# A change to a kernel

A Trainium2 kernel in raw Bass. Each change is traced through the code before it is run; then its result is given, and at the end why.

## The inputs

From the reference program:

~~~python
D_MODEL = 1024
BATCH = 1
SEQ = 1024
DEPTH = 2
DEC_BATCH = 8
DEC_SEQ = 1
PAST_LEN = 2048
PAGE_SIZE = 128
N_A = (DEPTH + 1) // 2
N_B = DEPTH - N_A
A_HEADS = 4
A_INNER = D_MODEL
A_HDIM = A_INNER // A_HEADS
CONV_W = 4
A_CHUNK = 128
B_GROUPS = ((128, 1), (512, 4), (2048, 16))
N_GROUPS = len(B_GROUPS)
B_HEADS = 4
B_HDIM = D_MODEL // 8
B_WIDTH = B_HEADS * B_HDIM
B_BLOCK = 128
N_MEM = 256
M_HEADS = 4
M_HDIM = D_MODEL // 8
M_WIDTH = M_HEADS * M_HDIM
ROPE_THETA = 10000.0
EPS = 1e-6
A_IN = 3 * A_INNER + 2 * M_WIDTH
B_IN = N_GROUPS * B_WIDTH + B_WIDTH + 2 * M_WIDTH
KV_B = N_GROUPS * 2 * B_WIDTH
kernel_name = 'yoco_mlstm_dilated_attn_step'
~~~

The reference program's inputs, by name, type and shape:

~~~text
x_prompt: float32 [1, 1024, 1024]
x_sample: float32 [8, 1, 1024]
mem_prompt: float32 [1, 256, 1024]
state_conv: float32 [1, 8, 3, 1024]
state_C: float32 [1, 8, 4, 256, 256]
state_n: float32 [1, 8, 4, 256]
state_m: float32 [1, 8, 4]
cache_win0: float32 [8, 128, 2, 4, 128]
cache_win1: float32 [8, 512, 2, 4, 128]
cache_win2: float32 [8, 2048, 2, 4, 128]
cache_mem_kv: float32 [2, 8, 256, 2, 4, 128]
g_pre: float32 [2, 1024]
g_post: float32 [2, 1024]
w_in_a: float32 [1, 1024, 4096]
conv_w_a: float32 [1, 4, 1024]
conv_b_a: float32 [1, 1024]
w_q_a: float32 [1, 4, 256, 256]
w_k_a: float32 [1, 4, 256, 256]
w_v_a: float32 [1, 4, 256, 256]
w_if_a: float32 [1, 3072, 8]
b_if_a: float32 [1, 8]
g_hn_a: float32 [1, 1024]
skip_a: float32 [1, 1024]
w_out_a: float32 [1, 1536, 1024]
g_kv: float32 [1024]
w_kv_b: float32 [1024, 3072]
w_in_b: float32 [1, 1024, 3072]
w_out_b: float32 [1, 1024, 1024]
w_mkv: float32 [2, 1024, 1024]
~~~

## The kernel

This version passes the check below. Parts that the changes do not touch are left out, as marked.

~~~python
import itertools
from contextlib import ExitStack
import concourse.bass as bass
from concourse import mybir
F32 = mybir.dt.float32
BF16 = mybir.dt.bfloat16
ALU = mybir.AluOpType
ACT = mybir.ActivationFunctionType
AX = mybir.AxisListType
P = 128
T = 1024
NS = 8
W = T + NS
# ... lines 14 to 16 left out
H = 4
HP = H * NS
CH = 128
NCH = T // CH
NMEM = 256
# ... lines 22 to 24 left out
NEG = -1e30
ROW_STATE, ROW_CW, ROW_CB, ROW_GPRE, ROW_GPOST, ROW_GHN, ROW_SKIP, ROW_GKV, NROW = 0, 24, 28, 29, 31, 33, 34, 35, 36
C_ID, C_ONE, C_AVG_D, C_AVG_H, C_CAUSAL, C_SEL = 0, 128, 256, 384, 512, 640
# ... lines 28 to 31 left out
        self.sem, self.n = sem, 0
    def up(self, by=1):
        self.n += by
        return self.sem
def build(nc, a, o):
    with ExitStack() as ctx:
# ... lines 38 to 40 left out
        def sig(name):
            if name not in signals:
                signals[name] = Signal(ctx.enter_context(nc.semaphore(name)))
            return signals[name]
        HT = sb("HT", [P, KT * W])
        BIG = sb("BIG", [P, 24 * W])
        WT = 1040
        WK = sb("WK", [P, 8 * WT])
        SLOT = 1536
        NSLOT = 3
        RING = sb("RING", [P, NSLOT * SLOT])
        TRIG = sb("TRIG", [P, 2 * W])
        CST = sb("CST", [P, C_END])
        VEC = sb("VEC", [P, KT, NROW])
        XTRA = sb("XTRA", [P, NCH * 3 * CH])
# ... lines 56 to 59 left out
        SM = sb("SM", [P, 660])
        PS = ctx.enter_context(nc.psum_tensor("PS", [P, 8, 512], F32))
# ... lines 62 to 71 left out
        ident = CST[:, C_ID:C_ID + P]
# ... lines 73 to 87 left out
        SN, TMP32, WK32, NN32 = (XTRA[64:96, at:at + 256] for at in (768, 1024, 1280, 1536))
# ... lines 89 to 93 left out
        MPV = SM[0:H, 120:129]
# ... lines 95 to 97 left out
        CQ = SM[:, 228:292].rearrange("p (v i) -> p v i", v=2)
# ... lines 99 to 186 left out
        ITEM = {it["name"]: n for n, it in enumerate(items)}
        job_done = sig("job_done")
        job_read = {"act": sig("job_read_by_act"), "dve": sig("job_read_by_dve")}
        def slot_of(name):
            return 3 * (JOB[name] % 2)
# ... lines 192 to 197 left out
        def read_of(name):
            r, n = read_count(JOB[name])
            return job_read[r].sem, n
# ... lines 201 to 208 left out
        for n, it in enumerate(items):
# ... lines 210 to 219 left out
        def load_item(sp, name):
# ... lines 221 to 224 left out
            at = (n % NSLOT) * SLOT
# ... lines 226 to 233 left out
        def scale_item(pool, name):
# ... lines 235 to 237 left out
            at = (n % NSLOT) * SLOT
# ... lines 239 to 241 left out
        def ring(name):
            at = (ITEM[name] % NSLOT) * SLOT
# ... lines 244 to 266 left out
        def xt0(kt, lo=0, hi=W):
# ... lines 268 to 353 left out
        def stage0_act(act):
# ... lines 355 to 357 left out
            own = sig("xt_copied")
            own2 = sig("memkv_read")
            def memory_out(l):
                act.wait_ge(sig("memkv_steps").sem, KT * (l + 1))
                for nt in range(2):
                    at = 22 * W if l == 0 else 0
# ... lines 364 to 483 left out
        def stage1_act(act):
# ... lines 485 to 547 left out
            act.dma_start(o["conv_p"][0, 0], UR[0:3, :]).then_inc(sig("conv_saved").sem, 16)
            act.dma_start(o["conv_s"][0, :, 2, :], UR[3:11, :]).then_inc(sig("conv_saved").sem, 16)
            nc.scalar.activation(VS, tiles[:, 4:6, :, T:W], ACT.Copy).then_inc(sig("v_cols").up(), 1)
            act.wait_ge(job_done.sem, done("rows_s"))
            s = slot_of("rows_s")
            nc.scalar.activation(QKVN[:, 0:512], PS[0:HP, s, :], ACT.Copy)
            nc.scalar.activation(QKVN[:, 512:768], PS[0:HP, s + 1, 0:256], ACT.Copy).then_inc(job_read["act"].up(), 1)
# ... lines 555 to 557 left out
        def stage1_dve(dve):
            for j in range(8):
                dve.wait_ge(*read_of(f"u{j}"))
# ... lines 561 to 571 left out
                nc.vector.tensor_scalar(x[:, T:W], new, cw[3], vec(ROW_CB, j), ALU.mult, ALU.add).then_inc(step.up(), 1)
# ... lines 573 to 583 left out
            dve.wait_ge(*read_of("gates"))
            dve.wait_ge(sig("gate_act").sem, 3)
            nc.vector.memset(MPV[:, 0:1], 0.0)
            nc.vector.scalar_tensor_tensor(out=row(1), in0=row(1), scalar=0.0, in1=row(2), op0=ALU.min,
                                           op1=ALU.subtract).then_inc(step.up(), 1)
            dve.wait_ge(step.sem, step.n)
            nc.vector.tensor_copy(SM[0:H, 344:352], row(1, T, W)).then_inc(sig("sample_gates_ready").up(), 1)
            nc.vector.tensor_copy(SM[0:H, 352:360], row(0, T, W)).then_inc(sig("sample_gates_ready").up(), 1)
# ... lines 592 to 598 left out
            nc.vector.tensor_tensor(row(4, 0, T), row(0, 0, T), row(3, 0, T), ALU.subtract).then_inc(sig("a_rows_ready").up(), 1)
            dve.wait_ge(sig("a_rows_ready").sem, sig("a_rows_ready").n)
            for c in range(NCH):
                end = (c + 1) * CH
                nc.vector.tensor_tensor_scan(row(5, c * CH, end), ones[0:H, :], row(4, c * CH, end),
                                             MPV[:, c:c + 1], ALU.mult, ALU.max).then_inc(step.up(), 1)
                dve.wait_ge(step.sem, step.n)
                nc.vector.tensor_tensor(MPV[:, c + 1:c + 2], row(5, end - 1, end), row(3, end - 1, end),
                                        ALU.add).then_inc(step.up(), 1)
                dve.wait_ge(step.sem, step.n)
            m = row(5, 0, T).rearrange("h (c t) -> h c t", c=NCH)
            nc.vector.tensor_scalar(RR[:, :, 0, :], m, -1.0, None, ALU.mult).then_inc(step.up(), 1)
            dve.wait_ge(step.sem, step.n)
            mp = MPV[:, 0:NCH].unsqueeze(2).to_broadcast([H, NCH, CH])
            nc.vector.tensor_tensor(RR[:, :, 1, :], RR[:, :, 0, :], mp, ALU.add)
            nc.vector.tensor_tensor(
                RR[:, :, 2, :], RR[:, :, 0, :], row(3, 0, T).rearrange("h (c t) -> h c t", c=NCH), ALU.subtract).then_inc(sig("rows_ready").up(), 1)
        s_out = sig("outputs_stored")
        CV = 260
        CT = WK[:, 0:2 * H * CV].rearrange("p (h k n) -> p h k n", h=H, k=2)
        BS = WK[:, 2080:5152].rearrange("p (b h x t) -> p b h x t", b=3, h=H, x=2)
        VA = WK[:, 5152:5672].rearrange("p (b n) -> p b n", b=2)
        KW = WK[:, 5672:6184].rearrange("p (b n) -> p b n", b=2)
        DD = WK[:, 6184:6440].rearrange("p (b n) -> p b n", b=2)
# ... lines 623 to 630 stand in the diff
            return BIG[:, at:at + 2 * W].rearrange("p (k n) -> p k n", k=2)[:, :, c * CH:(c + 1) * CH]
        def stage2_sp(sp):
            sp.wait_ge(sig("rows_exp").sem, 1)
# ... lines 634 to 636 left out
            for c in range(NCH):
                if c >= 3:
                    sp.wait_ge(sig("ct_done").sem, H * (c - 2))
# ... lines 640 to 645 stand in the diff
                if c == 0:
                    pool.wait_ge(s_zero.sem, 7)
                row = BS[:, c % 3, :, 0, :]
                nc.gpsimd.tensor_tensor(row, row, causal.unsqueeze(1).to_broadcast([P, H, CH]),
                                        ALU.add).then_inc(sig("rows_masked").up(), 1)
        def stage2_pe(pe):
            pe.wait_ge(*read_of("o0_1"))
            pe.wait_ge(sig("rows_exp").sem, 1)
            for c in range(NCH):
                last = nc.tensor.transpose(PS[:, 5, c * H:(c + 1) * H], RR[:, c, 2, :], ident[0:H, 0:H])
            last.then_inc(sig("floor_turned").up(), 1)
            for n in range(NU + 2):
                if n < NU:
# ... lines 659 to 667 left out
                        pe.wait_ge(sig("kw_ready").sem, n - 1)
                    for kt in range(2):
                        nc.tensor.transpose(PS[:, 2 + n % 2, 256 + kt * P:256 + (kt + 1) * P], v[:, kt, :], ident)
# ... lines 671 to 676 stand in the diff
                    pe.wait_ge(sig("hn_ready").sem, w + 1)
                    for e in range(2):
                        last = nc.tensor.transpose(PS[:, 6 + e, 384:512], HN[:, w % 2, e * P:(e + 1) * P], ident)
                    last.then_inc(sig("h_turned").up(), 1)
                if 1 <= n <= NU:
# ... lines 682 to 689 left out
                    if c > 0:
                        for kt in range(2):
                            last = nc.tensor.matmul(out, QD[:, b, kt, :], CT[:, h, kt, 0:257],
# ... lines 693 to 695 left out
                    if u >= 1:
                        pe.wait_ge(sig("h_copied").sem, u)
                        pe.wait_ge(sig("ct_done").sem, u)
# ... lines 699 to 701 left out
                    last.then_inc(sig("update_done").up(), 1)
        def stage2_act(act):
            act.wait_ge(sig("floor_turned").sem, 1)
            nc.scalar.activation(FLOOR.rearrange("p c h -> p (c h)"), PS[:, 5, 0:NU],
# ... lines 706 to 711 stand in the diff
                    if n >= 2:
                        act.wait_ge(sig("update_done").sem, n - 1)
                    nc.scalar.activation(VA[:, b, 0:256], PS[:, 2 + b, 256:512], ACT.Copy).then_inc(sig("va_ready").up(), 1)
                if n >= 2:
                    w = n - 2
                    act.wait_ge(sig("h_turned").sem, w + 1)
                    nc.scalar.activation(qk_view(w % H, 0, w // H), PS[:, 6:8, 384:512],
                                         ACT.Copy).then_inc(sig("h_copied").up(), 1)
                if n < NU:
# ... lines 721 to 727 left out
                    nc.scalar.activation(KW[:, b, :], PS[:, 2 + b, 0:256], ACT.Copy,
                                         scale=DD[:, b, P - 1:P]).then_inc(sig("kw_ready").up(), 1)
                if 1 <= n <= NU:
# ... lines 731 to 734 left out
                    nc.scalar.activation(HN[:, u % 2, :], PS[:, 4 + u % 2, 0:256], ACT.Copy,
                                         scale=DEN[:, u % 2, 1:2]).then_inc(sig("hn_ready").up(), 1)
        def stage2_dve(dve):
# ... lines 738 to 741 left out
            dve.wait_ge(sig("conv_saved").sem, 32)
            for n in range(NU + 1):
                if n < NU:
                    c, h, b = n // H, n % H, n % 2
                    if h == 0:
                        dve.wait_ge(sig(f"rows{c % 3}_broadcast").sem, 16 * (c // 3 + 1))
                    if n >= 2:
                        dve.wait_ge(sig("num_done").sem, n - 1)
                    nc.vector.tensor_tensor(QD[:, b], qk_view(h, 0, c),
                                            BS[:, c % 3, h, 1, :].unsqueeze(1).to_broadcast([P, 2, CH]), ALU.mult)
                    dve.wait_ge(sig("scores_done").sem, n + 1)
# ... lines 753 to 758 stand in the diff
                    den, inv = PS[:, 4 + b, 256:257], DEN[:, b, 0:1]
                    dve.wait_ge(sig("num_done").sem, u + 1)
                    if u == 0:
                        dve.wait_ge(sig("floor_ready").sem, 1)
                    nc.vector.scalar_tensor_tensor(out=inv, in0=den, scalar=-1.0, in1=FLOOR[:, c, h:h + 1],
# ... lines 764 to 769 left out
                    nc.vector.reciprocal(DEN[:, b, 1:2], inv).then_inc(sig("den_ready").up(), 1)
                    dve.wait_ge(sig("update_done").sem, u + 1)
                    for kt in range(2):
                        new = PS[:, 6 + kt, 0:257]
                        if c == 0:
                            last = nc.vector.tensor_copy(CT[:, h, kt, 0:257], new)
                        else:
                            last = nc.vector.scalar_tensor_tensor(out=CT[:, h, kt, 0:257], in0=CT[:, h, kt, 0:257],
# ... lines 778 to 815 stand in the diff
            for name in ("o0_0", "o0_1", "zg0_0"):
                load_item(sp, name)
            sp.wait_ge(sig("sample_gates_ready").sem, 2)
            sp.dma_start(sg_d.rearrange("x h b -> h x b"), SM[0:H, 344:360].rearrange("h (x b) -> h x b", x=2))\
                .then_inc(sig("gates_saved").sem, 16)
            sp.wait_ge(sig("gates_saved").sem, 16)
            for x in range(2):
                sp.dma_start(SC32[:, 1 + x:2 + x], sg_d[x].rearrange("h (b a) -> (h b) a", a=1))\
                    .then_inc(sig("pair_inputs").sem, 16)
            for h in range(H):
                rows = slice(64 + h * NS, 64 + (h + 1) * NS)
# ... lines 827 to 862 stand in the diff
        def pair_scalars_sp(sp):
            sp.wait_ge(sig("pair_scalars").sem, 1)
            back = sig("pair_saved").sem
            sp.dma_start(qw_d[:, 0:256], QKVN[:, 0:256]).then_inc(back, 16)
            sp.dma_start(qw_d[:, 256:512], WK32).then_inc(back, 16)
# ... lines 868 to 908 stand in the diff
                c = CTP[:, buf, vt * 256:(vt + 1) * 256]
                last = nc.vector.scalar_tensor_tensor(out=c, in0=QWP[:, buf, 256:512], scalar=VS[:, vt, h, b:b + 1],
# ... lines 911 to 933 stand in the diff
        def average(pe, name, h, summed):
            pe.wait_ge(*slot_free(name))
            pe.wait_ge(sig(summed).sem, h + 1)
            for b in range(3):
                last = nc.tensor.matmul(PS[:, slot_of(name) + b, 0:SEG], avg_h,
                                        big(h * 6 + 2, b * SEG, (b + 1) * SEG), start=True, stop=True)
            last.then_inc(job_done.up(), 1)
        def stage3_pe(pe):
            for h in range(H):
                if h > 0:
                    pe_proj(pe, f"o{h}_0", ht)
# ... lines 945 to 950 stand in the diff
        def head3_pe(pe, h):
            if h == 0:
                average(pe, "mean3", 3, "values_summed")
            if h == 1:
                average(pe, "var3", 3, "squares_summed")
        def squares_act(act, h):
            act.wait_ge(*read_of(f"mean{h}"))
            nc.scalar.activation(BIG[:, (h * 6 + 2) * W:(h * 6 + 4) * W], hq(h),
                                 ACT.Square).then_inc(sig("squares").up(), 1)
        def root(act, h):
# ... lines 961 to 964 left out
            act.wait_ge(*read_of(f"var{h}"))
            nc.scalar.activation(wk(7), wk(7), ACT.Exp, scale=-0.5).then_inc(sig("head_root").up(), 1)
        def head3_act(act, h):
            if h == 0:
                squares_act(act, 3)
# ... lines 970 to 977 stand in the diff
                    pair_act(act, next(pairs))
            decay(2)
            for h in range(H):
# ... lines 981 to 986 stand in the diff
                        decay(2)
                    squares_act(act, h - 1)
                for e in range(2):
# ... lines 990 to 996 left out
        def stage3_dve(dve):
            def finish(h):
                dve.wait_ge(sig("head_root").sem, h + 1)
                dve.wait_ge(sig(f"xc_pair{h % 2}").sem, 32 * (h // 2 + 1))
                for e in range(2):
# ... lines 1002 to 1005 left out
                    nc.vector.scalar_tensor_tensor(out=x, in0=wk(2 * (h % 2) + e),
                                                   scalar=vec(ROW_SKIP, j), in1=x,
                                                   op0=ALU.mult, op1=ALU.add).then_inc(step.up(), 1)
                    dve.wait_ge(step.sem, step.n)
                dve.wait_ge(*read_of(f"zg{h}_1"))
                nc.vector.tensor_tensor(hq(h), hq(h), BIG[:, (h * 6 + 4) * W:(h * 6 + 6) * W],
                                        ALU.mult).then_inc(sig("y_ready").up(), 1)
            def sum_squares(h):
                dve.wait_ge(sig("squares").sem, h + 1)
                nc.vector.tensor_tensor(big(h * 6 + 2), big(h * 6 + 2), big(h * 6 + 3),
                                        ALU.add).then_inc(sig("squares_summed").up(), 1)
            def center(h):
                dve.wait_ge(job_done.sem, done(f"mean{h}"))
                for e in range(2):
                    last = nc.vector.tensor_tensor(seg3(big(h * 6 + e)), seg3(big(h * 6 + e)), slot3(f"mean{h}"),
# ... lines 1021 to 1028 stand in the diff
                for i in range(4):
                    pair_dve(dve, h * NS + i)
                if h > 0:
                    center(h - 1)
# ... lines 1033 to 1039 left out
                c1, c2 = (COEF[:, pairs, x].unsqueeze(1).to_broadcast([P, 2, NS]) for x in range(2))
# ... lines 1041 to 1044 left out
                nc.vector.tensor_tensor(t0, CQ[:, :, pairs], c1, ALU.mult)
                nc.vector.tensor_tensor(t1, v, c2, ALU.mult).then_inc(step.up(), 1)
                dve.wait_ge(step.sem, step.n)
                nc.vector.tensor_tensor(
                    hq(h).rearrange("p (v w) -> p v w", v=2)[:, :, T:W], t0, t1, ALU.add).then_inc(sig("hs_sample").up(), 1)
                dve.wait_ge(sig("hs_sample").sem, sig("hs_sample").n)
                dve.wait_ge(*read_of(f"o{h}_1"))
                gate = TRIG[:, 0:2 * W] if h == 0 else BIG[:, (h * 6 + 2) * W:(h * 6 + 4) * W]
                nc.vector.tensor_tensor(hq(h), hq(h), gate, ALU.mult).then_inc(sig("gated").up(), 1)
                dve.wait_ge(sig("gated").sem, sig("gated").n)
                nc.vector.tensor_tensor(big(h * 6 + 2), big(h * 6), big(h * 6 + 1),
                                        ALU.add).then_inc(sig("values_summed").up(), 1)
# ... lines 1057 to 1064 left out
        def attend_pe(pe, name):
            c = ATT[name]
            for i in range(10):
# ... lines 1068 to 1080 left out
                if i >= 2:
# ... lines 1082 to 1086 left out
                    for h in range(H):
                        for t in range(n):
                            at = h * nk + t * P
# ... lines 1090 to 1092 left out
                if 1 <= i < 9:
# ... lines 1094 to 1097 left out
                    for h in range(H):
                        if h % 2 == 0:
                            pe.wait_ge(sig("probs_scaled").sem, 2 * w + 1 + h // 2)
                        for t in range(n):
                            at = (h % 2) * nk + t * P
# ... lines 1103 to 1130 left out
        def attend_dve(dve, name, between=lambda i: None):
            c = ATT[name]
            negmax, total, inv = c["stat"][0], c["stat"][1], c["stat"][2]
            for i in range(10):
                u = c["base"] + i
                if 1 <= i < 9:
                    w, nk = u - 1, c["nk"](i - 1)
                    for half in range(2):
                        at = 4 * (i - 1) + 2 * half
# ... lines 1140 to 1146 left out
                if i < 8:
# ... lines 1148 to 1150 left out
                    own = sig("max_ready")
# ... lines 1152 to 1164 left out
        def samples(name, nt, base, key, value, query, tiles, queries, prods, misc, free, new=None, bank=None,
                    scale=SCALE, by_tile=False):
            m = {}
            at = 0
# ... lines 1169 to 1185 left out
        def sample_load(sp, name, n):
            c = SMP[name]
            n_u = c["nt"] * NS
            s, v, buf = tile_count(c, n)
# ... lines 1190 to 1207 left out
        def samples_pool(pool, name, units):
            c = SMP[name]
            for n in units:
                s, v, buf = tile_count(c, n)
# ... lines 1212 to 1306 left out
        def sample_values_pe(pe, name, n):
# ... lines 1308 to 1314 left out
            sem, v, buf = tile_count(c, n_u + n)
            pe.wait_ge(sem.sem, v)
            for h in range(H):
                at = t * HP + h * NS + b
# ... lines 1319 to 1352 left out
        def memory_jobs(x, l, q_tile, z_tile, w0):
            def pe_part(pe, after_qm=lambda h: None, before=lambda name: None):
# ... lines 1355 to 1366 left out
                for h in range(H):
                    for t in range(2):
                        at = (h % 2) * NMEM + t * P
# ... lines 1370 to 1374 left out
            def act_part(act, after_qm=lambda h: None):
# ... lines 1376 to 1384 left out
                for h in range(H):
# ... lines 1386 to 1388 left out
                    if h == 0:
                        act.wait_ge(job_done.sem, done(f"qs{x}"))
                        rows = TRIG[0:HP, 1100:1100 + P]
# ... lines 1392 to 1415 left out
        def load_memory_kv(sp, l, dst=MKV):
# ... lines 1417 to 1437 left out
        def xt5(kt, lo=0, hi=W):
# ... lines 1439 to 1557 left out
        CLASSES = (1, 4, 8)
# ... lines 1559 to 1614 left out
        def stat_of(a, s):
            i, pair = s // 2, s % 2
# ... lines 1617 to 1637 left out
        def output_rows(g, i):
            w, rows = block_of(g, i, merge_d.rearrange("(j r) g n -> g r j n", r=CLASSES[g])[g])
            return w[rows]
        def turned_v(g, h, i):
            x, rows = block_of(g, i, [natural(big(v_tile(h), 0, T), CLASSES[g])[:, :, r] for r in range(CLASSES[g])])
# ... lines 1643 to 1645 left out
        samples("D", 3, 16, key=lambda b, t: wins[t][b, :, 0, :], value=lambda b, t: wins[t][b, :, 1, :],
                query=lambda b, t: qs_d[2 + t].rearrange("(h b) d -> b h d", b=NS)[b],
                tiles=FREE[0:4], queries=FREE[4:6], prods=FREE[6:8], misc=XTRA[:, 1696:3072], free=None,
# ... lines 1649 to 1654 left out
        def xt7(kt, lo=0, hi=W):
            return big(8 + kt, lo, hi)
        def store_rows(sp, g, i):
            if i not in OWN[g]:
                return
            kn = OWN[g].index(i)
# ... lines 1661 to 1666 left out
        def load_merge(sp, c):
            if c >= 3:
                sp.wait_ge(sig("merged_turned").sem, c - 2)
            sp.dma_start(MERGE[c % 3], merge_d[c * P:(c + 1) * P]).then_inc(sig(f"merge{c % 3}_loaded").sem, 16)
# ... lines 1671 to 1677 stand in the diff
            for n in range(2):
                sp.dma_start(MASKF[n:P:2, M_PAIR:M_END], a["c_masks"][64 * n:64 * (n + 1), M_PAIR:M_END])\
                    .then_inc(sig("layer_b_constants").sem, 16)
            values = iter(range(3 * NS, 6 * NS))
            b_units = iter(range(4 * NS))
            for x in range(NSEG):
# ... lines 1684 to 1695 left out
                if x == SHARES:
                    for n in range(3):
                        sp.wait_ge(*out_stored(2, (6, 7, 5)[n]))
                    for g in range(3):
                        sp.dma_start(STATS[:, :, g, :], merge_d.rearrange("(c p) g n -> p c g n", p=P)[:, :, g, 512:520],
                                     allow_slow_non_contiguous=True).then_inc(sig("stats_loaded").sem, 16)
# ... lines 1702 to 1727 left out
        def move(pool, name):
# ... lines 1729 to 1740 left out
            nc.gpsimd.tensor_tensor(perm(dst[:, 0:T], d), natural(big(tmp, 0, T), d),
                                    natural(big(tmp + 1, 0, T), d), ALU.add).then_inc(sig("rotated").up(), 1)
# ... lines 1743 to 1789 left out
        def memory_keys_pe(pe):
            pe.wait_ge(sig("memory_loaded").sem, 32)
            pe.wait_ge(sig("small_read").sem, 2)
            for h in range(H):
                for t in range(2):
                    at = (h % 2) * NMEM + t * P
                    last = nc.tensor.transpose(PS[:, 3 + h // 2, at:at + P], MKV_B[:, t, h * P:(h + 1) * P], ident)
            last.then_inc(sig("memory_keys_turned").up(), 1)
        def step_pe(pe, g, s):
            u = unit(g, s)
            if s < 16:
                i, pair = s // 2, s % 2
# ... lines 1802 to 1837 left out
            if s >= 2:
                w, i, pair = u - 2, (s - 2) // 2, s % 2
# ... lines 1840 to 1985 left out
        def step_act(act, g, s):
# ... lines 1987 to 2001 left out
            if 1 <= s <= 16:
# ... lines 2003 to 2006 left out
                nc.scalar.activation(PROB_T[:, w % 2, 0:2 * nk], PS[:, 5, 0:2 * nk],
                                     ACT.Copy).then_inc(sig("turned_copied").up(), 1)
        def segment_act(act, x):
# ... lines 2010 to 2029 left out
            nc.scalar.activation(big(tile, b * SEG, (b + 1) * SEG), PS[:, b, 0:SEG],
                                 ACT.Copy).then_inc(sig("segments_read_by_act").up(), 1)
        def merged_act(act, c):
            act.wait_ge(sig(f"merge{c % 3}_loaded").sem, 16 * (c // 3 + 1))
# ... lines 2034 to 2039 left out
        def layer_b_act(act):
            for x in range(NSEG + 1):
# ... lines 2042 to 2045 left out
                if x == TURN_MKV:
                    act.wait_ge(sig("memory_keys_turned").sem, 1)
                    act.wait_ge(*count("out_ready", unit(2, 16)))
                    nc.scalar.activation(MKT_B.rearrange("p (b n) -> p b n", b=2), PS[:, 3:5, :],
                                         ACT.Copy, scale=SCALE).then_inc(sig("memory_keys_ready").up(), 1)
                if x == QUERY_B:
                    act.wait_ge(sig("query_rows_turned").sem, 4)
                    nc.scalar.activation(ROWS_B, PS[0:HP, 5, 0:P], ACT.Copy).then_inc(sig("query_rows_read").up(), 1)
# ... lines 2054 to 2059 left out
                if x == SHARES + 1:
# ... lines 2061 to 2063 left out
                    nc.scalar.activation(BIG[:, 4 * W:8 * W], BIG[:, 4 * W:8 * W],
# ... lines 2065 to 2071 left out
                if x == first_seg("qmB3") + 2:
                    act.wait_ge(*seg_read(x))
                    nc.scalar.activation(HSS.rearrange("p (h b) -> p h b", h=H),
                                         cols4(16, 1, T, W), ACT.Copy).then_inc(sig("query_cols").up(), 1)
            samples_act(act, "B")
            act.wait_ge(*seg_read(NSEG - 1))
            nc.scalar.activation(BIG[:, 20 * W:24 * W], BIG[:, 20 * W:24 * W], ACT.Silu).then_inc(sig("tables_applied").up(), 1)
            samples_turned_act(act, "B")
            out_act(act, "B", 1)
            for t in range(9):
                n = P if t < 8 else NS
# ... lines 2083 to 2089 stand in the diff
                                     PS[0:n, s:s + 2, :], ACT.Copy).then_inc(job_read["act"].up(), 1)
# ... lines 2091 to 2098 stand in the diff
        def step_dve(dve, g, s):
            u = unit(g, s)
            if s < 16:
                i, nk = s // 2, nk_of(g, s // 2)
# ... lines 2103 to 2108 left out
            if g == 3 and s < 16:
                dve.wait_ge(*count("probs_ready", u + 1))
                inv = INV[:, 2 * s:2 * s + 2]
                nc.vector.reciprocal(inv, total).then_inc(step.up(), 1)
# ... lines 2113 to 2117 left out
            if s >= 2:
                w, i, pair = u - 2, (s - 2) // 2, s % 2
                ps = PS[:, 6 + w % 2, 0:2 * P]
                dve.wait_ge(*count("out_ready", w + 1))
                if g < 3:
                    ins = nc.vector.tensor_copy(OUTR[:, i % 3, 2 * P * pair:2 * P * (pair + 1)], ps)
# ... lines 2124 to 2143 left out
        def shares_dve(dve):
            def do(ins):
                ins.then_inc(step.up(), 1)
                dve.wait_ge(step.sem, step.n)
# ... lines 2148 to 2157 left out
            for g in range(3):
                ins = nc.vector.tensor_tensor(total[:, :, g, :], total[:, :, g, :], SHARE[:, :, g, :], ALU.mult)
# ... lines 2160 to 2163 left out
            for g in range(3):
                ins = nc.vector.tensor_tensor(SHARE[:, :, g, :], SHARE[:, :, g, :], top, ALU.mult)
# ... lines 2166 to 2185 left out
        def layer_b_dve(dve):
            def do(ins):
                ins.then_inc(step.up(), 1)
                dve.wait_ge(step.sem, step.n)
            def windows_out(ps):
# ... lines 2191 to 2194 left out
                for g in range(3):
                    p_new = m["turned"][:, (3 + g) * HP:(4 + g) * HP]
                    do(nc.vector.tensor_tensor(t, p_new, KVS[:, g, 1, :], ALU.mult))
                    ins = nc.vector.tensor_tensor(y, y, t, ALU.add)
# ... lines 2199 to 2239 left out
        with nc.Block() as block:
            @block.sync
            def _(sp):
# ... lines 2243 to 2245 left out
                stage2_sp(sp)
                stage2_end_sp(sp)
                stage3_sp(sp)
# ... lines 2249 to 2260 stand in the diff
                stage2_pool(pool)
                stage3_pool(pool)
                stage4_pool(pool)
# ... lines 2264 to 2303 left out
def constants():
# ... lines 2305 to 2313 left out
    own = np.where(j <= i, 0.0, NEG)
    pair = np.where((j <= i) & (i // 64 == j // 64), 0.0, NEG)
# ... lines 2316 to 2339 left out
~~~

## The check

Each version is built for the chip and then run in the instruction-level simulator with its race detector on. The run must end, and the outputs must be finite and agree with the reference within bounds. A version can fail by a data race, a semaphore race, a deadlock, NaN or inf, wrong values, a read of memory that it has not written, or a refusal by the build. The simulator fills memory that was never written with NaN and refuses most reads of bytes that still belong to an earlier tile.

## Change 1, to the kernel above

~~~diff
--- before.py
+++ after.py
@@ -623,8 +623,8 @@
         SCT = WK[:, 6440:6696].rearrange("p (b n) -> p b n", b=2)
         QD = WK[:, 6696:7208].rearrange("p (b k n) -> p b k n", b=2, k=2)
         HN = WK[:, 7208:7720].rearrange("p (b n) -> p b n", b=2)
-        FLOOR = SM[:, 132:164].rearrange("p (c h) -> p c h", h=H)
-        DEN = SM[:, 164:168].rearrange("p (b x) -> p b x", b=2)
+        FLOOR = SM[:, 360:392].rearrange("p (c h) -> p c h", h=H)
+        DEN = SM[:, 392:396].rearrange("p (b x) -> p b x", b=2)
         NU = NCH * H
         def qk_view(h, x, c):
             at = (h * 6 + 2 * x) * W
@@ -640,6 +640,11 @@
                 sp.dma_start(BS[:, c % 3].rearrange("p h x t -> p (h x t)"),
                              rr_d[c].rearrange("h x t -> (h x t)").partition_broadcast(P))\
                     .then_inc(sig(f"rows{c % 3}_broadcast").sem, 16)
+                if c == 3:
+                    pair_scalars_sp(sp)
+            sp.wait_ge(sig("states_saved").sem, 128)
+            for i in range(3):
+                pair_load(sp, i)
         def stage2_pool(pool):
             for c in range(NCH):
                 pool.wait_ge(sig(f"rows{c % 3}_broadcast").sem, 16 * (c // 3 + 1))
@@ -671,6 +676,9 @@
                     for kt in range(2):
                         last = nc.tensor.transpose(PS[:, 2 + n % 2, kt * P:(kt + 1) * P], k[:, kt, :], ident)
                     last.then_inc(sig("kv_turned").up(), 1)
+                if n == NU + 1:
+                    for h in range(2):
+                        state_turn_pe(pe, h)
                 if n >= 2:
                     w = n - 2
                     pe.wait_ge(sig("ct_done").sem, w + 1)
@@ -706,6 +714,8 @@
                                  ACT.Copy).then_inc(sig("floor_ready").up(), 1)
             for n in range(NU + 2):
                 b = n % 2
+                if n == 8:
+                    pair_scalars_act(act)
                 if n < NU:
                     c, h = n // H, n % H
                     act.wait_ge(sig("kv_turned").sem, n + 1)
@@ -753,6 +763,8 @@
                     dve.wait_ge(sig("d_ready").sem, n + 1)
                     nc.vector.tensor_tensor(SCT[:, b, :], PS[:, b, 0:CH], DD[:, b, :],
                                             ALU.mult).then_inc(sig("sc_ready").up(), 1)
+                if n in (6, 10):
+                    pair_scalars_dve(dve, (6, 10).index(n))
                 if n >= 1:
                     u = n - 1
                     c, h, b = u // H, u % H, u % 2
@@ -778,38 +790,38 @@
                                                                   scalar=BS[:, c % 3, h, 1, CH - 1:CH], in1=new,
                                                                   op0=ALU.mult, op1=ALU.add)
                     last.then_inc(sig("ct_done").up(), 1)
-        CO = WK[:, 3072:4096 + 1024].rearrange("p (b n) -> p b n", b=2)
+        CO = BIG[:, 20 * W:20 * W + 2048].rearrange("p (h n) -> p h n", h=H)
+        def state_bank(h):
+            return 3 - slot_of("zg0_0") + h if h < 2 else 4 + h
+        def state_turn_pe(pe, h):
+            pe.wait_ge(sig("ct_done").sem, NU - H + h + 1)
+            for vt in range(2):
+                for kt in range(2):
+                    last = nc.tensor.transpose(PS[:, state_bank(h), vt * 256 + kt * P:vt * 256 + (kt + 1) * P],
+                                               CT[:, h, kt, vt * P:(vt + 1) * P], ident)
+            last.then_inc(sig("c_turned").up(), 1)
         def stage2_end_pe(pe):
-            pe.wait_ge(sig("ct_done").sem, NU)
-            for h in range(H):
-                if h >= 2:
-                    pe.wait_ge(sig("c_copied").sem, h - 1)
-                for vt in range(2):
-                    for kt in range(2):
-                        last = nc.tensor.transpose(PS[:, 2 * (h % 2), vt * 256 + kt * P:vt * 256 + (kt + 1) * P],
-                                                   CT[:, h, kt, vt * P:(vt + 1) * P], ident)
-                last.then_inc(sig("c_turned").up(), 1)
-            pe.wait_ge(sig("c_copied").sem, H)
+            pe.wait_ge(sig("h_copied").sem, NU)
+            for h in range(2, H):
+                state_turn_pe(pe, h)
         def stage2_end_act(act):
-            own = sig("c_copied")
             for h in range(H):
                 act.wait_ge(sig("c_turned").sem, h + 1)
-                if h >= 2:
-                    act.wait_ge(sig(f"rows{h % 2}_out").sem, 16)
-                nc.scalar.activation(CO[:, h % 2, 0:512], PS[:, 2 * (h % 2), :], ACT.Copy).then_inc(own.up(), 1)
-                act.wait_ge(own.sem, own.n)
+                nc.scalar.activation(CO[:, h, :], PS[:, state_bank(h), :], ACT.Copy).then_inc(sig("c_copied").up(), 1)
+            for h in range(H):
+                act.wait_ge(sig("c_copied").sem, h + 1)
                 act.dma_start(o["C_p"][0, 0, h].rearrange("(v p) k -> p v k", p=P),
-                              CO[:, h % 2, 0:512].rearrange("p (v k) -> p v k", v=2))\
-                    .then_inc(sig(f"rows{h % 2}_out").sem, 16)
+                              CO[:, h, :].rearrange("p (v k) -> p v k", v=2)).then_inc(sig("conv_saved").sem, 16)
         def stage2_end_sp(sp):
             sp.wait_ge(sig("ct_done").sem, NU)
             for h in range(H):
                 for kt in range(2):
                     sp.dma_start(o["n_p"][0, 0, h, kt * P:(kt + 1) * P].rearrange("(p a) -> p a", a=1),
-                                 CT[:, h, kt, 256:257]).then_inc(sig("n_saved").sem, 16)
-            sp.dma_start(o["m_p"].rearrange("a b h -> h (a b)"), MPV[:, NCH:NCH + 1]).then_inc(sig("n_saved").sem, 16)
-        CTP, QWP, PRP = (WK[:, 4 * WT + at:4 * WT + at + 1024].rearrange("p (b n) -> p b n", b=2)
-                         for at in (0, 1024, 2048))
+                                 CT[:, h, kt, 256:257]).then_inc(sig("states_saved").sem, 16)
+            sp.dma_start(o["m_p"].rearrange("a b h -> h (a b)"), MPV[:, NCH:NCH + 1]).then_inc(sig("states_saved").sem, 16)
+        CTP, QWP = (XTRA[:, :].rearrange("p (b n) -> p b n", b=3)[:, :, at:at + 512] for at in (0, 512))
+        PRP = WK[:, 4 * WT:4 * WT + 1024].rearrange("p (b n) -> p b n", b=2)
+        STATES = 128 + 16 * (2 * H + 1)
         def hq(h):
             return BIG[:, h * 6 * W:(h * 6 + 2) * W]
         def gates_sp(sp):
@@ -827,36 +839,38 @@
                 sp.dma_start(XTRA[rows, 768:1024], a["state_n"][0, :, h, :]).then_inc(sig("pair_inputs").sem, 16)
                 sp.dma_start(XTRA[rows, 1792:1793], a["state_m"][0, :, h:h + 1],
                              allow_slow_non_contiguous=True).then_inc(sig("pair_inputs").sem, 16)
-        def pair_scalars_dve(dve):
+        def pair_scalars_dve(dve, part):
             def col(i, n=1):
                 return SC32[:, i:i + n]
             def do(ins):
                 ins.then_inc(step.up(), 1)
                 dve.wait_ge(step.sem, step.n)
-            dve.wait_ge(*read_of("rows_s"))
-            dve.wait_ge(sig("pair_inputs").sem, 16 * 10)
             q, k = QKVN[:, 0:256], QKVN[:, 256:512]
-            do(nc.vector.tensor_tensor(col(3), col(1), col(0), ALU.add))
-            do(nc.vector.tensor_tensor(col(4), col(3), col(2), ALU.max))
-            nc.vector.tensor_tensor(col(5), col(3), col(4), ALU.subtract)
-            nc.vector.tensor_tensor(col(6), col(2), col(4), ALU.subtract)
-            nc.vector.tensor_scalar(col(7), col(4), -1.0, None, ALU.mult).then_inc(sig("pair_exp_args").up(), 1)
-            nc.vector.tensor_tensor_reduce(TMP32, q, k, 1.0, 0.0, ALU.mult, ALU.add, col(8))
-            do(nc.vector.tensor_tensor_reduce(NN32, q, SN, 1.0, 0.0, ALU.mult, ALU.add, col(9)))
-            dve.wait_ge(sig("pair_exp").sem, 1)
-            do(nc.vector.tensor_tensor(col(10), col(8), col(6), ALU.mult))
-            do(nc.vector.scalar_tensor_tensor(out=col(11), in0=col(9), scalar=col(5), in1=col(10), op0=ALU.mult,
-                                              op1=ALU.add))
-            do(nc.vector.scalar_tensor_tensor(out=col(12), in0=col(11), scalar=-1.0, in1=col(7), op0=ALU.mult,
-                                              op1=ALU.max))
-            do(nc.vector.tensor_tensor(col(12), col(11), col(12), ALU.max))
-            do(nc.vector.reciprocal(col(12), col(12)))
-            nc.vector.tensor_tensor(col(13), col(5), col(12), ALU.mult)
-            nc.vector.tensor_tensor(col(14), col(10), col(12), ALU.mult)
-            nc.vector.tensor_copy(col(15), col(5))
-            do(nc.vector.tensor_scalar(WK32, k, col(6), None, ALU.mult))
-            nc.vector.scalar_tensor_tensor(out=NN32, in0=SN, scalar=col(5), in1=WK32,
-                                           op0=ALU.mult, op1=ALU.add).then_inc(sig("pair_scalars").up(), 1)
+            if part == 0:
+                dve.wait_ge(*read_of("rows_s"))
+                dve.wait_ge(sig("pair_inputs").sem, 16 * 10)
+                do(nc.vector.tensor_tensor(col(3), col(1), col(0), ALU.add))
+                do(nc.vector.tensor_tensor(col(4), col(3), col(2), ALU.max))
+                nc.vector.tensor_tensor(col(5), col(3), col(4), ALU.subtract)
+                nc.vector.tensor_tensor(col(6), col(2), col(4), ALU.subtract)
+                nc.vector.tensor_scalar(col(7), col(4), -1.0, None, ALU.mult).then_inc(sig("pair_exp_args").up(), 1)
+                nc.vector.tensor_tensor_reduce(TMP32, q, k, 1.0, 0.0, ALU.mult, ALU.add, col(8))
+                do(nc.vector.tensor_tensor_reduce(NN32, q, SN, 1.0, 0.0, ALU.mult, ALU.add, col(9)))
+            else:
+                dve.wait_ge(sig("pair_exp").sem, 1)
+                do(nc.vector.tensor_tensor(col(10), col(8), col(6), ALU.mult))
+                do(nc.vector.scalar_tensor_tensor(out=col(11), in0=col(9), scalar=col(5), in1=col(10), op0=ALU.mult,
+                                                  op1=ALU.add))
+                do(nc.vector.scalar_tensor_tensor(out=col(12), in0=col(11), scalar=-1.0, in1=col(7), op0=ALU.mult,
+                                                  op1=ALU.max))
+                do(nc.vector.tensor_tensor(col(12), col(11), col(12), ALU.max))
+                do(nc.vector.reciprocal(col(12), col(12)))
+                nc.vector.tensor_tensor(col(13), col(5), col(12), ALU.mult)
+                nc.vector.tensor_tensor(col(14), col(10), col(12), ALU.mult)
+                nc.vector.tensor_copy(col(15), col(5))
+                do(nc.vector.tensor_scalar(WK32, k, col(6), None, ALU.mult))
+                nc.vector.scalar_tensor_tensor(out=NN32, in0=SN, scalar=col(5), in1=WK32,
+                                               op0=ALU.mult, op1=ALU.add).then_inc(sig("pair_scalars").up(), 1)
         def pair_scalars_act(act):
             act.wait_ge(sig("pair_exp_args").sem, 1)
             nc.scalar.activation(SC32[:, 5:8], SC32[:, 5:8], ACT.Exp).then_inc(sig("pair_exp").up(), 1)
@@ -868,41 +882,45 @@
             sp.dma_start(cf_d, SC32[:, 13:16]).then_inc(back, 16)
             for h in range(H):
                 rows = slice(64 + h * NS, 64 + (h + 1) * NS)
-                sp.dma_start(o["n_s"][0, :, h, :], XTRA[rows, 1536:1792]).then_inc(sig("nm_saved").sem, 16)
+                sp.dma_start(o["n_s"][0, :, h, :], XTRA[rows, 1536:1792]).then_inc(sig("states_saved").sem, 16)
                 sp.dma_start(o["m_s"][0, :, h:h + 1], XTRA[rows, 1796:1797],
-                             allow_slow_non_contiguous=True).then_inc(sig("nm_saved").sem, 16)
+                             allow_slow_non_contiguous=True).then_inc(sig("states_saved").sem, 16)
             sp.wait_ge(sig("pair_saved").sem, 48)
             sp.dma_start(COEF, cf_d.rearrange("i k -> (i k)").partition_broadcast(P)
-                         .rearrange("p (i k) -> p i k", k=3)).then_inc(sig("coef_loaded").sem, 16)
+                         .rearrange("p (i k) -> p i k", k=3)).then_inc(sig("pair_inputs").sem, 16)
+        def pairs_stored(i):
+            return sig(f"rows{i % 3}_out").sem, 16 * (i // 3 + 1)
         def pair_load(sp, i):
-            h, b, buf = i // NS, i % NS, i % 2
-            if i >= 2:
-                sp.wait_ge(sig(f"rows{buf}_out").sem, 32 + 16 * (i // 2))
+            h, b, buf = i // NS, i % NS, i % 3
+            if i >= 3:
+                sp.wait_ge(*pairs_stored(i - 3))
             s = sig(f"pair{buf}_loaded").sem
             sp.dma_start(CTP[:, buf, :].rearrange("p (v k) -> p v k", v=2),
                          a["state_C"][0, b, h].rearrange("(v p) k -> p v k", p=P)).then_inc(s, 16)
             sp.dma_start(QWP[:, buf, :], qw_d[i].partition_broadcast(P)).then_inc(s, 16)
         def pair_store(sp, i):
-            h, b, buf = i // NS, i % NS, i % 2
+            h, b, buf = i // NS, i % NS, i % 3
             sp.wait_ge(sig("pair_done").sem, i + 1)
             sp.dma_start(o["C_s"][0, b, h].rearrange("(v p) k -> p v k", p=P),
                          CTP[:, buf, :].rearrange("p (v k) -> p v k", v=2)).then_inc(sig(f"rows{buf}_out").sem, 16)
         def pair_pool(pool, i):
-            buf = i % 2
-            pool.wait_ge(sig(f"pair{buf}_loaded").sem, 32 * (i // 2 + 1))
+            buf = i % 3
+            pool.wait_ge(sig(f"pair{buf}_loaded").sem, 32 * (i // 3 + 1))
             if i >= 2:
                 pool.wait_ge(sig("cq_done").sem, i - 1)
-            v2 = lambda x: x[:, buf, :].rearrange("p (v k) -> p v k", v=2)
+            else:
+                pool.wait_ge(sig("update_done").sem, NU)
             nc.gpsimd.tensor_tensor(
-                v2(PRP), v2(CTP), QWP[:, buf, 0:256].unsqueeze(1).to_broadcast([P, 2, 256]), ALU.mult).then_inc(sig("prod_done").up(), 1)
+                PRP[:, i % 2, :].rearrange("p (v k) -> p v k", v=2), CTP[:, buf, :].rearrange("p (v k) -> p v k", v=2),
+                QWP[:, buf, 0:256].unsqueeze(1).to_broadcast([P, 2, 256]), ALU.mult).then_inc(sig("prod_done").up(), 1)
         def pair_act(act, i):
             act.wait_ge(sig("prod_done").sem, i + 1)
-            nc.scalar.activation(CTP[:, i % 2, :], CTP[:, i % 2, :], ACT.Copy,
+            nc.scalar.activation(CTP[:, i % 3, :], CTP[:, i % 3, :], ACT.Copy,
                                  scale=COEF[:, i, 2:3]).then_inc(sig("c_decayed").up(), 1)
         def pair_dve(dve, i):
-            h, b, buf = i // NS, i % NS, i % 2
+            h, b, buf = i // NS, i % NS, i % 3
             dve.wait_ge(sig("prod_done").sem, i + 1)
-            nc.vector.tensor_reduce(CQ[:, :, i:i + 1], PRP[:, buf, :].rearrange(
+            nc.vector.tensor_reduce(CQ[:, :, i:i + 1], PRP[:, i % 2, :].rearrange(
                 "p (v k) -> p v k", v=2), AX.X, ALU.add).then_inc(sig("cq_done").up(), 1)
             dve.wait_ge(sig("c_decayed").sem, i + 1)
             for vt in range(2):
@@ -911,23 +929,18 @@
                                                       in1=c, op0=ALU.mult, op1=ALU.add)
             last.then_inc(sig("pair_done").up(), 1)
         def stage3_sp(sp):
-            pair_scalars_sp(sp)
+            sp.wait_ge(sig("c_copied").sem, H)
+            sp.wait_ge(sig("states_saved").sem, 128 + 16 * (2 * H + 1))
             for i in range(H * NS):
                 h = i // NS
-                if i == 0:
-                    sp.wait_ge(sig("n_saved").sem, 16 * 9)
-                    sp.wait_ge(sig("rows0_out").sem, 32)
-                    sp.wait_ge(sig("rows1_out").sem, 32)
-                if i >= 2:
-                    pair_store(sp, i - 2)
-                pair_load(sp, i)
+                pair_store(sp, i)
+                if 1 <= i < H * NS - 2:
+                    pair_load(sp, i + 2)
                 if i % NS == NS - 2:
                     if h >= 2:
                         sp.wait_ge(sig("y_ready").sem, h - 1)
                     for e in range(2):
                         sp.dma_start(wk(2 * (h % 2) + e), xc_d[2 * h + e]).then_inc(sig(f"xc_pair{h % 2}").up(16), 16)
-            for i in (30, 31):
-                pair_store(sp, i)
         def stage3_pool(pool):
             for i in range(H * NS):
                 pair_pool(pool, i)
@@ -945,6 +958,8 @@
                     pe_proj(pe, f"o{h}_1", ht)
                     average(pe, f"mean{h - 1}", h - 1, "values_summed")
                 pe_proj(pe, f"zg{h}_0", ht)
+                if h == 0:
+                    pe.wait_ge(sig("c_copied").sem, H)
                 if h > 0:
                     average(pe, f"var{h - 1}", h - 1, "squares_summed")
                 pe_proj(pe, f"zg{h}_1", ht)
@@ -970,8 +985,7 @@
             if h == 1:
                 root(act, 3)
         def stage3_act(act):
-            pair_scalars_act(act)
-            act.wait_ge(sig("coef_loaded").sem, 16)
+            act.wait_ge(sig("pair_inputs").sem, 16 * 11)
             pairs = iter(range(H * NS))
             def decay(n):
                 for _ in range(n):
@@ -981,6 +995,8 @@
                 if h > 0:
                     for e in range(2):
                         act.wait_ge(job_done.sem, done(f"o{h}_{e}"))
+                        if h == H - 1 and e == 0:
+                            act.wait_ge(sig("conv_saved").sem, 32 + 16 * H)
                         nc.scalar.activation(seg3(big(h * 6 + 2 + e)), slot3(f"o{h}_{e}"),
                                              ACT.Sigmoid).then_inc(job_read["act"].up(), 1)
                         load_ahead(act, f"o{h}_{e}")
@@ -1021,8 +1037,7 @@
                                                    ALU.subtract)
                 last.then_inc(job_read["dve"].up(), 1)
                 sum_squares(h)
-            pair_scalars_dve(dve)
-            dve.wait_ge(sig("coef_loaded").sem, 16)
+            dve.wait_ge(sig("pair_inputs").sem, 16 * 11)
             dve.wait_ge(sig("v_cols").sem, 1)
             dve.wait_ge(sig("h_copied").sem, NU)
             for h in range(H):
@@ -1671,7 +1686,8 @@
         def layer_b_sp(sp):
             for n in TILES[:3]:
                 load_item(sp, n)
-            sp.wait_ge(sig("nm_saved").sem, 16 * 8)
+            for i in range(H * NS - 3, H * NS):
+                sp.wait_ge(*pairs_stored(i))
             sp.wait_ge(sig("sample_out_read").sem, 1)
             sp.dma_start(TRIG[:, :], a["c_trig"]).then_inc(sig("layer_b_constants").sem, 16)
             sp.dma_start(MASKF[:, 0:M_PAIR], a["c_masks"][:, 0:M_PAIR]).then_inc(sig("layer_b_constants").sem, 16)
@@ -2083,7 +2099,7 @@
                 name = f"yt{t}"
                 act.wait_ge(job_done.sem, done(name))
                 if t >= 2:
-                    act.wait_ge(sig(f"rows{t % 2}_out").sem, 288 + 16 * (t // 2))
+                    act.wait_ge(sig(f"rows{t % 2}_out").sem, 176 + 16 * (t // 2))
                 s = slot_of(name)
                 row = WK[0:n, (t % 2) * WT:(t % 2) * WT + D]
                 nc.scalar.activation(row.rearrange("p (b n) -> p b n", b=2),
@@ -2091,8 +2107,8 @@
                 act.wait_ge(*read_of(name))
                 dst = o["y_prompt"][0, t * P:(t + 1) * P, :] if t < 8 else o["y_sample"].rearrange("b t d -> (b t) d")
                 act.dma_start(dst, row).then_inc(sig(f"rows{t % 2}_out").sem, 16)
-            act.wait_ge(sig("rows0_out").sem, 288 + 16 * 5)
-            act.wait_ge(sig("rows1_out").sem, 288 + 16 * 4)
+            act.wait_ge(sig("rows0_out").sem, 176 + 16 * 5)
+            act.wait_ge(sig("rows1_out").sem, 176 + 16 * 4)
             act.wait_ge(sig("new_rows_saved").sem, 16 * 24)
             for kn in last_two(2):
                 act.wait_ge(*kn_stored(2, kn))
@@ -2249,12 +2265,12 @@
                 stage4_sp(sp)
                 stage5_sp(sp)
                 layer_b_sp(sp)
-                sp.wait_ge(sig("n_saved").sem, 16 * 9)
+                sp.wait_ge(sig("rows2_out").sem, 160)
                 sp.wait_ge(s_out.sem, 16)
                 sp.wait_ge(sig("x1_saved").sem, 128)
-                sp.wait_ge(sig("nm_saved").sem, 128)
+                sp.wait_ge(sig("states_saved").sem, STATES)
                 sp.wait_ge(sig("memkv_saved").sem, 64)
-                sp.wait_ge(sig("conv_saved").sem, 32)
+                sp.wait_ge(sig("conv_saved").sem, 32 + 16 * H)
             @block.gpsimd
             def _(pool):
                 stage0_pool(pool)
~~~

### Trace

1. Inventory, in diff order.
 - FLOOR and DEN move to SM columns 360:392 and 392:396.
 - `stage2_sp` runs `pair_scalars_sp` at c == 3, then waits on `states_saved` and issues loads 0 to 2.
 - PE turns states 0 and 1 at n == NU+1.
 - ACT runs the pair exponent at n == 8; DVE runs scalar parts at n == 6 and n == 10.
 - CO moves to BIG from 20*W; states get four banks; C_p stores count on `conv_saved`.
 - CTP and QWP become three buffers in XTRA; PRP moves to WK 4160:5184.
 - `n_saved` and `nm_saved` merge into `states_saved`; `coef_loaded` merges into `pair_inputs`.
 - The pair rotation goes modulo 3; stage 3 gains and loses waits; `rows*_out` constants change from 288 to 176.

2. SM. FLOOR has 32 columns and DEN 4, so they end at 396 of 660. The gate copies use 344:360, which stops before them. COEF has 96 values and CQ starts at 228, so COEF at 132:228 is plausible and would explain the move, since COEF now lands while FLOOR is live. The definitions of COEF and VS are left out; no printed access hits 360:396 in this period.

3. Can the early scalars deadlock? DVE at n=6 waits `read_of("rows_s")` and `pair_inputs` 160, that is 2 + 8 DMAs from the earlier gate code. ACT at n=8 waits `pair_exp_args`. ACT n=7 has already used DEN for u=6, which DVE writes in its n=7, so DVE is beyond part 0. DVE at n=10 waits `pair_exp` 1, issued at the start of ACT n=8, and ACT n=10 has supplied `d_ready` 11 by then. SP at c=3 needs `ct_done` 4, issues broadcast 3 and waits for `pair_scalars` from DVE n=10, which needs broadcasts 0 to 2 only. Broadcast 4 is first needed at n=16. No cycle.

4. Scalar bytes. Part 0 leaves cols 3 to 9; its last `do` waits for completion on the in-order Vector queue. ACT rewrites 5:8; part 1 waits for it before reading col 6. K and SN in XTRA[64:96] are untouched between the parts, while RR's transposes read H rows starting elsewhere. Part 1's wait on WK32 precedes its reader.

5. `states_saved`. `pair_scalars_sp` issues 4*2 DMAs = 128, the only increments before `wait_ge(..., 128)`. The nine stores of `stage2_end_sp` are issued later on SP, giving 128+144 = 272 = STATES. The `pair_inputs` coefficient increment is issued only after DVE has passed its 160 wait, because SP waited for `pair_scalars`. So 176 is exact.

6. Do loads 0 to 2 clobber live XTRA? They cover 3*1024 = 3072 columns, exactly NCH*3*CH. QKVN, WK32 and the coefficient columns have been read once `pair_saved` is 48; NN32 and m once `states_saved` is 128. RR is read by the floor transposes, which precede every update on PE, and SP at c=7 has waited for `ct_done` 20. The RR-to-DRAM copy lies in lines 634 to 636, left out; the broadcasts of its DRAM result already need it landed. `pair_saved` also orders the reads of `qw_d`.

7. PRP against stage 2. BS buffer 2 is 4128:5152 and VA buffer 0 starts at 5152, so PRP 4160:5184 overlaps both. Pool waits `update_done` 32 for pairs 0 and 1. DVE reads BS after `update_done`, for the decay scalar: is that a race? The last chunk is c=7, 7%3 = 1, bytes of columns 3104:4128, below 4160. Buffer 2 was last used by c=5, and PE waited for `ct_done` 31 before update 31. VA is read only by matmuls finished by then, since matmuls complete in order. Later pairs wait `cq_done` i-1, which frees PRP i-2.

8. Turn of states 0 and 1. Banks are 3,4 if zg0_0 has slot 0, else 0,1. At n=33, bank 3 held k and v of n=31: KW and VA were copied before update 31 could run. Bank 4 held num 30: `hn_ready` 31 was waited at n=32, and DVE read den before that. Banks 0,1 held scores, read before `sc_ready` 32 and the numerator. ACT and DVE at n=32 touch banks 5, 6 and 7 only. CT for h is final at `ct_done` 29+h, and that is the wait. No bank collision and no stall.

9. States 2 and 3 take banks 6,7. `h_copied` 32 ends ACT's reads of 384:512, and `ct_done` 31, then 32, ends DVE's reads. ACT copies after each `c_turned`. zg0_0 occupies the three banks opposite to the state banks; bank 5, if among them, was freed by `hn_ready` 32. The removed final PE wait reappears as `c_copied` H before zg0_1, the first job on the other half.

10. CO covers 20640:22688; tile 22 starts at 22704, so v of head 3 is not touched. Tiles 20,21 are k of head 3, last read by PE at n=31, before `c_turned`. The sample k columns went through rows_s earlier. The DMA waits `c_copied` h+1. The next printed writer is the o3_0 sigmoid, on tile 20, preceded by `conv_saved` 32+64 = 96, which covers all four stores. The early DVE wait for 32 cannot be met by C_p stores, since these follow its work.

11. Stage 3 rotation. Loads 0,1,2 are early; i=1 loads 3 after `pairs_stored(0)` = rows0 ≥ 16; i=15 loads 17 after pair 14 on buffer 2, 16*5 = 80; i=29 loads 31 after pair 28. Each load sem steps by 32, matching `32 * (i // 3 + 1)`. Totals: buffers 0 and 1 have 11 stores, 176; buffer 2 has 10, 160. The y stores add 5 and 4, matching the ends. SP holds one value per semaphore in flight, since the reload waits for the store.

12. xc loads. At i=6 SP has waited for `c_copied` 4 and 272, so CT's readers are finished before wk(0), wk(1) are written. At i=14 wk(2), wk(3) overlay BS, and DVE is beyond stage 2. The load now follows `pair_done` 7 rather than 5. The unseen half of a head may call finish, but finish(0) belongs after head 0's gate and normalisation, so pair 6 is done; y_ready h-1 at i=22 needs finish(0) only. No cycle is printed.

13. Later XTRA reuse. The old `nm_saved` wait in `layer_b_sp` is replaced by stores 29, 30, 31 on three different semaphores: 160, 176, 176. This covers all XTRA store reads. Stages 4 and 5 uses in omitted lines are not visible. Operands stay SBUF for Pool, and ACT and DVE read PSUM legally.

14. No fault follows from the printed lines. The riskiest accesses are PRP over BS, closed by `pool.wait_ge(sig("update_done").sem, NU)` with chunk 7 in buffer 1, and the state turns into reused banks, closed by the `hn_ready` and `kw_ready` waits if they are banks 3 and 4, by `sc_ready` if they are banks 0 and 1, by `h_copied` and `ct_done` for banks 6 and 7, and by `c_copied` before zg0_1. The remaining risk is an unseen owner of SM 360:396 or of XTRA. The forecast is a pass.

Verdict before the run: it passes the check (chance of passing: 80 in 100).

### Result

The version passed the check. It also gave the right result on a Trainium2 chip.

## Why change 1 passed

A near version failed with a semaphore race:

~~~text
SemaphoreRace: Activation (I-2163) increments semaphore 131:states_saved from 224 to 240 and is not ordered after SP (I-188)'s wait for it >= 128, which can be met by SP (I-169) (incremented it to 16), SP (I-170) (incremented it to 32), SP (I-171) (incremented it to 48), SP (I-172) (incremented it to 64), SP (I-173) (incremented it to 80), SP (I-174) (incremented it to 96), SP (I-175) (incremented it to 112), SP (I-176) (incremented it to 128) and also by SP (I-170) (incremented it to 32), SP (I-171) (incremented it to 48), SP (I-172) (incremented it to 64), SP (I-173) (incremented it to 80), SP (I-174) (incremented it to 96), SP (I-175) (incremented it to 112), SP (I-176) (incremented it to [cut]
~~~

From that version to this one:

~~~diff
--- before.py
+++ after.py
@@ -812,5 +812,5 @@
                 act.wait_ge(sig("c_copied").sem, h + 1)
                 act.dma_start(o["C_p"][0, 0, h].rearrange("(v p) k -> p v k", p=P),
-                              CO[:, h, :].rearrange("p (v k) -> p v k", v=2)).then_inc(sig("states_saved").sem, 16)
+                              CO[:, h, :].rearrange("p (v k) -> p v k", v=2)).then_inc(sig("conv_saved").sem, 16)
         def stage2_end_sp(sp):
             sp.wait_ge(sig("ct_done").sem, NU)
@@ -822,5 +822,5 @@
         CTP, QWP = (XTRA[:, :].rearrange("p (b n) -> p b n", b=3)[:, :, at:at + 512] for at in (0, 512))
         PRP = WK[:, 4 * WT:4 * WT + 1024].rearrange("p (b n) -> p b n", b=2)
-        STATES = 128 + 16 * (2 * H + 1) + 16 * H
+        STATES = 128 + 16 * (2 * H + 1)
         def hq(h):
             return BIG[:, h * 6 * W:(h * 6 + 2) * W]
@@ -997,5 +997,5 @@
                         act.wait_ge(job_done.sem, done(f"o{h}_{e}"))
                         if h == H - 1 and e == 0:
-                            act.wait_ge(sig("states_saved").sem, STATES)
+                            act.wait_ge(sig("conv_saved").sem, 32 + 16 * H)
                         nc.scalar.activation(seg3(big(h * 6 + 2 + e)), slot3(f"o{h}_{e}"),
                                              ACT.Sigmoid).then_inc(job_read["act"].up(), 1)
@@ -2271,5 +2271,5 @@
                 sp.wait_ge(sig("states_saved").sem, STATES)
                 sp.wait_ge(sig("memkv_saved").sem, 64)
-                sp.wait_ge(sig("conv_saved").sem, 32)
+                sp.wait_ge(sig("conv_saved").sem, 32 + 16 * H)
             @block.gpsimd
             def _(pool):
~~~

The easiest place to break was the shared store counter. `sp.wait_ge(sig("states_saved").sem, 128)` must mean that the eight `n_s` and `m_s` stores have landed, because `pair_load` then overwrites the XTRA bytes they read. That meaning needs every other increment of `states_saved` to be ordered after the wait or after the increments of those eight stores. The nine `n_p` and `m_p` stores are: SP issues them later on its own queue, which gives 128 + 144 = 272.

In the near version the `C_p` stores, issued from ACT, also used `states_saved`. ACT reaches them through `c_turned` and `c_copied`, and nothing there waits for SP to pass 128 or for the eight stores to land. The message reports this: Activation I-2163 raises the semaphore from 224 to 240, unordered after SP I-188's wait, while SP I-169 to I-176 are the eight intended stores. I-2163 is likely one of the `C_p` stores. The rule is that an increment outside the set that a wait counts, if it could help to meet that wait, must be ordered after the wait or after the increments that the wait counted.

Here the stores count on `conv_saved`. Its early wait, `dve.wait_ge(sig("conv_saved").sem, 32)`, precedes DVE's stage 2 loop, which makes every `ct_done` increment. Each `C_p` store follows `ct_done`, then `c_turned`, then `c_copied`, so it is ordered after that wait. The later waits ask for 32 + 64 = 96, the full total.

The trace in hindsight. The forecast was right. Steps 5 and 10 decided it; step 14 did not list that counter among the riskiest places.

Step 9 is false: "`ct_done` 31, then 32, ends DVE's reads". State 2 waits only for 31, and DVE still reads banks 6 and 7 for unit 31. What protects it is `pe.wait_ge(sig("ct_done").sem, w + 1)` at n = 33, which is 32.

Step 14's `kw_ready` closure for bank 3 is not printed: the shown wait reaches 30 at n = 31. `hn_ready` 31 covers it through ACT's in-order queue.

Step 2's COEF placement, step 8's VA and KW claim, and step 12's place for `finish(0)` rested on left-out lines. The pass settles the doubts over SM 360:396 and XTRA for the run made.

To carry over. When stores from several queues are merged onto one semaphore, check for each partial wait that every increment outside its intended set is ordered after that wait or after the increments of that set, not only that the final total is right.
